# A change to a kernel

A Trainium2 kernel in raw Bass. Each change is traced through the code before it is run; then its result is given, and at the end why.

## The inputs

From the reference program:

~~~python
D_MODEL = 1024
BATCH = 1
SEQ = 128
DEPTH = 2
DEC_BATCH = 1
DEC_SEQ = 1024
PAST_LEN = 128
GRID_W = 64
N_MIXERS = 3
N_SC = len(range(0, DEPTH, N_MIXERS))
N_MLA = len(range(1, DEPTH, N_MIXERS))
N_HY = len(range(2, DEPTH, N_MIXERS))
D_FF = 4 * D_MODEL
MOD_CHUNKS = 6
EPS = 1e-6
N_HEADS = 16
QK_NOPE = 64
ROPE_DIM = 32
AXIS_ROPE = ROPE_DIM // 2
QK_DIM = QK_NOPE + ROPE_DIM
V_DIM = 64
Q_RANK = 384
KV_RANK = 256
ROPE_THETA = 10000.0
Q_BLOCK = 128
HY_EMB = 33
HY_BANDS = (HY_EMB - 1) // 2
HY_ORDER = 64
HY_TARGET = 1e-2
HY_FAST = 0.3
HY_SLOW = 1.5
kernel_name = 'hybrid_conv_mla_hyena_diffusion_step'
F32 = jnp.float32
~~~

The reference program's inputs, by name, type and shape:

~~~text
x_prompt: float32 [1, 128, 1024]
x_sample: float32 [1, 1024, 1024]
cache_ckv: float32 [1, 1, 128, 256]
cache_kpe: float32 [1, 1, 128, 32]
c: float32 [1, 1024]
c_ctx: float32 [1024]
norm1_g: float32 [2, 1024]
norm2_g: float32 [2, 1024]
mod_w: float32 [2, 1024, 6144]
mod_b: float32 [2, 6144]
mlp_w1: float32 [2, 1024, 4096]
mlp_w2: float32 [2, 4096, 1024]
sc_w_in: float32 [1, 1024, 3072]
sc_conv_w: float32 [1, 3, 1024]
sc_conv_b: float32 [1, 1024]
sc_w_out: float32 [1, 1024, 1024]
mla_w_dq: float32 [1, 1024, 384]
mla_q_norm_g: float32 [1, 384]
mla_w_uq: float32 [1, 384, 1536]
mla_w_dkv: float32 [1, 1024, 288]
mla_kv_norm_g: float32 [1, 256]
mla_w_ukv: float32 [1, 256, 2048]
mla_qn_g: float32 [1, 96]
mla_kn_g: float32 [1, 96]
mla_w_o: float32 [1, 1024, 1024]
hy_w_in: float32 [0, 1024, 3072]
hy_conv_w: float32 [0, 3, 3072]
hy_conv_b: float32 [0, 3072]
hy_f_w0: float32 [0, 33, 64]
hy_f_b0: float32 [0, 64]
hy_f_w1: float32 [0, 64, 64]
hy_f_b1: float32 [0, 64]
hy_f_w2: float32 [0, 64, 64]
hy_f_b2: float32 [0, 64]
hy_f_w3: float32 [0, 64, 2048]
hy_sin_freq: float32 [0, 64]
hy_bias: float32 [0, 1024]
hy_w_out: float32 [0, 1024, 1024]
~~~

## The kernel

This version passes the check below. Parts that the changes do not touch are left out, as marked.

~~~python
from contextlib import ExitStack
import concourse.bass as bass
from concourse import mybir
from concourse.alu_op_type import AluOpType as ALU
ACT = mybir.ActivationFunctionType
AX_X = mybir.AxisListType.X
F32 = mybir.dt.float32
F32R = mybir.dt.float32r
ds = bass.ds
P = 128
D = 1024
KT = D // P
NS, NP = 1024, 128
N = NS + NP
NT = N // P
TB = 384
BANK = 512
FF = 4 * D
HT = 4
CHUNKS = FF // (HT * P)
MODS = 6 * KT
FIRST_MODS = 2 * KT
MOD_SLOTS = 8
EPS = 1e-6
HEADS, NOPE, ROPE, QK, VD = 16, 64, 32, 96, 64
QR, KVR = 384, 256
QT, CT = QR // P, KVR // P
# ... lines 28 to 34 left out
WSLOT = 1024
LAYERS = 2
# ... lines 37 to 46 left out
MLP_BLOCKS = CHUNKS * BLOCKS_CHUNK
# ... lines 48 to 50 left out
B_LAT = B_MLP0 + MLP_BLOCKS
B_ATT = B_LAT + QT + CT + 1
# ... lines 53 to 62 left out
def block_dmas(b):
    if B_ATT <= b <= B_WO:
        return 3 if (b - B_ATT) % 2 == 0 else 2
    return 1
def block_words(b):
    if B_ATT <= b < B_WO:
        return QT * 2 * QK + CT * 2 * NOPE if (b - B_ATT) % 2 == 0 else CT * 2 * VD
    return WSLOT
def raw_loaded(b):
    return 16 * sum(block_dmas(k) for k in range(b % 2, b + 1, 2))
def block_stages(b):
    if B_ATT <= b < B_WO:
        return 0
    for start in (B_MLP0, B_MLP1):
        if start <= b < start + MLP_BLOCKS:
            return 1 if (b - start) % BLOCKS_CHUNK < HT else 2
    return 1
NORM_STAGES = {B_IN: 1, B_MLP0: 1, B_LAT: 1, B_ATT: 2, B_MLP1: 1}
# ... lines 81 to 85 left out
def attention_released(b):
    p, odd = divmod(b - B_ATT, 2)
# ... lines 88 to 90 left out
class Place:
    def __init__(self, **at):
        self.at, self.step, self.i = dict(at), {}, None
    def enter(self, i, **step):
        self.i, self.step, self.entered = i, step, dict(self.at)
    def leave(self, turns):
        for k, n in self.step.items():
            assert self.at[k] - self.entered[k] == n, (k, self.at[k] - self.entered[k], n)
            self.at[k] = self.entered[k] + n * turns
        for k in self.at:
            assert k in self.step or self.at[k] == self.entered[k], k
        self.i, self.step = None, {}
    def count(self, key, back=0, f=lambda n: n):
        n = self.at[key] - back
        v = f(n)
        if self.i is None or not self.step.get(key):
            return v
        return self.i * (f(n + self.step[key]) - v) + v
def build(nc, T, outs):
    y_prompt, y_sample, new_ckv, new_kpe = outs
    with ExitStack() as ctx:
        def sem(name):
            return ctx.enter_context(nc.semaphore(name))
# ... lines 114 to 124 left out
        ones = new("ones", [P, P])
        trig = new("trig", [P, 2, NT, ROPE])
        eps = new("eps", [P, 1])
# ... lines 128 to 130 left out
        cond = new("cond", [P, KT, 2])
        cond_tmp = new("cond_tmp", [P, KT, 2])
        gain = new("gain", [P, 4, KT, 2])
        rstd = new("rstd", [P, N])
# ... lines 135 to 142 left out
        w_raw = [new(f"w_raw{s}", [P, WSLOT]) for s in range(2)]
        w_hi = [new(f"w_hi{s}", [P, WSLOT], F32R) for s in range(2)]
        w_lo = [new(f"w_lo{s}", [P, WSLOT], F32R) for s in range(2)]
        G0 = cursor[0]
        v32 = new("v32", [P, KT, N])
        hid_hi = at("hid_hi", [P, HT, N], F32R, G0)
        hid_lo = at("hid_lo", [P, HT, N], F32R, G0 + HT * N * 4)
        mod_first = at("mod_first", [P, MOD_SLOTS, WSLOT], F32, G0)
# ... lines 151 to 159 left out
        x_in = at("x_in", [P, NT, D], F32, H0)
        vec_in = at("vec_in", [P, 2, P], F32, H0 + NT * D * 4)
        y_out = at("y_out", [P, NT, D], F32, H0)
# ... lines 163 to 168 left out
        mod_raw = [new(f"mod_raw{s}", [P, WSLOT]) for s in range(2)]
        TW = N + 4
        tmp = [new(f"tmp{s}", [P, TW]) for s in range(4)]
# ... lines 172 to 183 left out
        for s in range(PR):
            p32.append(new(f"p32_{s}", [P, BANK]))
            p_lo.append(at(f"p_lo{s}", [P, BANK], F32R, cursor[0] - BANK * 4))
            p_hi.append(new(f"p_hi{s}", [P, BANK], F32R))
        sums = new("sums", [P, N])
# ... lines 189 to 193 left out
        ps = nc.alloc_psum_tensor("ps", [P, 8 * BANK], F32)
        def bank(k, n=BANK):
            return ps[:, k * BANK:k * BANK + n]
        def stage_ps(s):
            return ps[:, 3 * (s % 2) * BANK:3 * (s % 2 + 1) * BANK].rearrange("p (t n) -> p t n", t=3)[:, :, 0:TB]
        def parts(s, tile):
            v = stage_ps(s)
# ... lines 201 to 206 stand in the diff
            return k % 3 * BANK
        def pv_ps(g, rows_, n):
            return ps[rows_, (5 + g % 3) * BANK:(5 + g % 3) * BANK + n]
        SEGS = ((0, NS, 0), (NS, N, 1))
        w_loaded = [sem(f"w_loaded{s}") for s in range(2)]
        m_loaded = [sem(f"m_loaded{s}") for s in range(2)]
        mf_loaded = [sem(f"mf_loaded{s}") for s in range(MOD_SLOTS)]
        x_loaded = [sem(f"x_loaded{s}") for s in range(3)]
        w_hi_done = sem("w_hi_done")
# ... lines 216 to 221 stand in the diff
        gains_in = sem("gains_in")
        vec_loaded = sem("vec_loaded")
        turn_mm = sem("turn_mm")
        turn_out = sem("turn_out")
        cond_act = sem("cond_act")
        cond_ready = sem("cond_ready")
# ... lines 228 to 233 left out
        h_lo_done = sem("h_lo_done")
# ... lines 235 to 271 left out
        def _(sp):
            L = Place(b=0, m=FIRST_MODS)
            def load(*pieces):
                s = L.at["b"] % 2
                for piece in pieces:
                    sp.lower_ap_dma(piece[3])
                if L.i is not None or L.at["b"] >= 2:
                    sp.wait_ge(w_lo_done, L.count("b", 1))
                for off, kt, n, src in pieces:
                    dst = w_raw[s][:, off:off + kt * n].rearrange("p (k n) -> p k n", k=kt)
                    sp.dma_start(dst, src).then_inc(w_loaded[s], 16)
                L.at["b"] += 1
            def load_mod(l, col):
                s = L.at["m"] % 2
# ... lines 286 to 292 stand in the diff
            for name, src in (("norm1_g", T["norm1_g"].rearrange("l (m p) -> (l m) p", p=P)),
                              ("norm2_g", T["norm2_g"].rearrange("l (m p) -> (l m) p", p=P)),
                              ("conv_w", T["sc_conv_w"].rearrange("l w (m p) -> (l w m) p", p=P)),
                              ("conv_b", T["sc_conv_b"].rearrange("l (m p) -> (l m) p", p=P)),
# ... lines 297 to 301 left out
                sp.dma_start(vec_in[a:z, 1, :], src).then_inc(vec_loaded, 16)
            sp.dma_start(ident[:, :], T["ident"]).then_inc(const_in, 16)
            xs = T["x_sample"][0].rearrange("(t p) n -> p t n", p=P)
            for g in range(2):
                sp.dma_start(x_in[:, 4 * g:4 * g + 4, :], xs[:, 4 * g:4 * g + 4, :]).then_inc(x_loaded[g], 16)
            sp.dma_start(x_in[:, NS // P, :], T["x_prompt"][0]).then_inc(x_loaded[2], 16)
            for m in range(FIRST_MODS):
                if m >= MOD_SLOTS:
                    sp.wait_ge(mod_mm, m - MOD_SLOTS + 1)
                sp.dma_start(mod_first[:, m % MOD_SLOTS, :].rearrange("p (k n) -> p k n", k=KT),
                             mod_v[0][:, :, m * P:(m + 1) * P]).then_inc(mf_loaded[m % MOD_SLOTS], 16)
            sp.dma_start(trig[:, :, :, :], T["trig"]).then_inc(gains_in, 16)
            sp.dma_start(kpe[:, CACHE_K, :], T["cache_kpe"][0, 0]).then_inc(gains_in, 16)
            sp.dma_start(g_q[:, :], T["mla_qn_g"].to_broadcast([P, QK])).then_inc(gains_in, 16)
            sp.dma_start(g_k[:, :], T["mla_kn_g"].to_broadcast([P, QK])).then_inc(gains_in, 16)
            def load_in(f, m):
                for k, part in enumerate((1, 2, 0)):
                    load((0, KT, P, win_v[:, :, ds(f * P + part * D, P)]))
                    load_mod(0, m * P + k * P)
            load_in(0, FIRST_MODS)
            load_in(1, FIRST_MODS + 3)
            with sp.Fori(1, KT // 2) as i:
                L.enter(i - 1, b=6, m=6)
                for f in range(2):
                    load_in(i * 2 + f, i * 6 + (FIRST_MODS + 3 * f))
                L.leave(KT // 2 - 1)
            with sp.Fori(0, KT // 2) as i:
                L.enter(i, b=2, m=2)
# ... lines 330 to 332 left out
                L.leave(KT // 2)
            def load_mlp(l, mods):
                with sp.Fori(0, CHUNKS) as c:
                    L.enter(c, b=2 * HT, m=6 if mods else 0)
                    for k in range(2 * HT):
                        if k < HT:
                            load((0, KT, P, w1_v[l][:, :, ds(c * HT * P + k * P, P)]))
                        else:
                            load((0, HT, 2 * P, w2_v[l][:, ds(c * HT, HT), (k - HT) * 2 * P:(k - HT + 1) * 2 * P]))
                        if mods and k < 6:
                            load_mod(1, c * 6 * P + k * P)
                    L.leave(CHUNKS)
            load_mlp(0, True)
            if LAYERS > 1:
                for col in (0, P):
                    load((0, KT, P, dq_v[:, :, col:col + P]))
                sp.wait_ge(stage_done, stages_through(B_LAT - 1))
                sp.dma_start(cache_in[:, :], T["cache_ckv"][0, 0]).then_inc(cache_loaded, 16)
# ... lines 351 to 353 left out
                with sp.Fori(0, PAIRS) as p:
                    L.enter(p, b=2)
# ... lines 356 to 359 left out
                    L.leave(PAIRS)
                load(*[(a * P, z - a, P, wo_v[:, a:z, 0:P]) for a, z in ((0, 3), (3, 6), (6, KT))])
                load((0, KT, P, wo_v[:, :, P:2 * P]))
                sp.wait_ge(sums_used, 3 + 3 * PAIRS)
                sp.dma_start(x[:, :, :], x_dram).then_inc(x_back, 16)
                with sp.Fori(1, KT // 2) as i:
                    L.enter(i - 1, b=2)
                    for j in range(2):
                        load((0, KT, P, wo_v[:, :, ds(i * 2 * P + j * P, P)]))
                    L.leave(KT // 2 - 1)
                load_mlp(1, False)
            for t in range(NT):
                sp.wait_ge(turn_out, TURNS - 2 * NT + 2 * t + 2)
                dst = y_prompt[0] if t == NT - 1 else y_sample[0, t * P:(t + 1) * P, :]
                sp.dma_start(dst, y_out[:, t, :]).then_inc(y_stored, 16)
# ... lines 375 to 384 stand in the diff
                pool.tensor_tensor(w_lo[s][:, 0:words], w_raw[s][:, 0:words], w_hi[s][:, 0:words].bitcast(F32),
                                   ALU.subtract).then_inc(w_lo_done, 1)
                L.at["b"] += 1
            def split_pairs(n):
                with pool.Fori(0, n) as i:
                    L.enter(i, b=2)
                    split_lo()
                    split_lo()
                    L.leave(n)
            def p_low(head, j):
                n = NP if j == STEPS - 1 else BANK
                s = (head * STEPS + j) % PR
                pool.wait_ge(p_hi_done, A.count("j", -1))
# ... lines 398 to 404 stand in the diff
                done = {}
                for part, value, signal in ((v_hi[:, :, VD:2 * VD], 1.0, p_free), (v_lo[:, :, VD:2 * VD], 0.0, p_free),
                                            (qT_lo[0][QK:QROWS, :], 0.0, p_free),
                                            (qT_lo[1][QK:QROWS, :], 0.0, arena_ready),
# ... lines 409 to 414 left out
                split_lo(block_words(B_ATT))
                split_lo(block_words(B_ATT + 1))
                split_lo(block_words(B_ATT))
                with pool.Fori(0, PAIRS - 1) as p:
                    L.enter(p, b=2)
                    A.enter(p, j=2 * STEPS)
                    for head in range(2):
                        for j in range(STEPS):
                            p_low(head, j)
                            if j == SPLIT_AT:
                                split_lo(block_words(B_ATT + 1) if head == 0 else WSLOT)
                    A.leave(PAIRS - 1)
                    L.leave(PAIRS - 1)
# ... lines 428 to 430 left out
                split_lo()
                split_pairs((B_END - B_WO - 2) // 2)
        @block.scalar
        def _(act):
            L = Place(b=0, s=2, hid=0)
            C = dict(sq=0, acc=0, t=0, h=0)
            A = Place(j=0, u=0, r=0, p=0)
            def split_hi(words=WSLOT):
# ... lines 439 to 441 left out
                if B_ATT <= b - 2 < B_WO:
                    act.wait_ge(unit_done, L.count("b", 2, attention_released))
                elif L.i is not None or b >= 2:
# ... lines 445 to 447 left out
            def rms(src, n, width):
                for j in range(n):
                    before = C["acc"] + (max(j - 2, 1) if j >= 2 else 0)
                    if before:
                        act.wait_ge(acc_done, before)
                    act.activation(tmp[j % 2][:, 0:N], src(j), ACT.Square, scale=width ** -0.5).then_inc(sq_done, 1)
                C["acc"] += n - 1
# ... lines 455 to 463 stand in the diff
                    for a, z, c in SEGS:
                        ins = act.activation(h_hi[:, j, a:z], tmp[j % 2][:, a:z], ACT.Identity,
                                             bias=mod[:, shift + j, c:c + 1])
                    ins.then_inc(h_hi_done, 1)
                    C["t"] += 1
# ... lines 469 to 471 left out
            def out_blocks(apart=False):
# ... lines 473 to 479 left out
                with act.Fori(0, n) as i:
                    L.enter(i, b=2, s=2)
                    two()
                    L.leave(n)
            def chunk(last=False):
                for k in range(2 * HT):
                    if not (last and k == 2 * HT - 1):
                        split_hi()
                    if k < HT:
                        act.wait_ge(stage_done, L.count("s", 1))
                        act.activation(cols3(tmp[0][:, 0:N]), stage_ps(L.at["s"]), ACT.Relu).then_inc(relu_done, 1)
                        L.at["s"] += 1
                        act.wait_ge(stage_free, L.count("s"))
                        act.activation(hid_hi[:, k, :], tmp[1][:, 0:N], ACT.Copy).then_inc(hid_hi_done, 1)
# ... lines 494 to 496 left out
            def mlp(last=False):
                n = CHUNKS - 1 if last else CHUNKS
                with act.Fori(0, n) as c:
                    L.enter(c, b=2 * HT, s=3 * HT, hid=HT)
                    chunk()
                    L.leave(n)
                if last:
                    chunk(True)
            act.wait_ge(turn_out, 2)
            for k, name in enumerate(("c", "c_ctx")):
                a, z = VEC[name]
# ... lines 508 to 515 stand in the diff
                    if k % 3 == 0:
                        act.wait_ge(stage_done, L.count("s", 1))
                        act.wait_ge(stage_free, L.count("s"))
                        act.activation(cols3(tmp[0][:, 0:N]), stage_ps(L.at["s"]), ACT.Copy).then_inc(stage_free, 1)
                    L.at["s"] += 1
            with act.Fori(0, KT // 2) as i:
                L.enter(i, b=6, s=6)
                in_blocks()
                L.leave(KT // 2)
            act.wait_ge(stage_free, L.at["s"])
            split_rows(v32)
            out_blocks()
            norm(0, 1)
            mlp(last=LAYERS == 1)
            if LAYERS > 1:
                norm(1, 0)
                for k in range(QT + CT + 1):
                    split_hi(block_words(L.at["b"]))
                    L.at["s"] += 1
                    if k == 0:
                        act.wait_ge(h_lo_done, 4 * KT)
                        act.dma_start(x_dram, x[:, :, :]).then_inc(x_spilled, 16)
                act.wait_ge(stage_free, L.at["s"])
                rms(lambda j: ql[:, j, :], QT, QR)
# ... lines 540 to 543 left out
                rms(lambda j: ckv[:, j, 0:N], CT, KVR)
# ... lines 545 to 555 left out
                def v_units(k):
                    for a, z in groups(KTILES, 4):
                        b0 = unit_ps(k)
                        unit_high(v_cols(v_hi, a, z), ps[:, b0:b0 + (z - a) * 2 * VD].rearrange(
                            "p (t h n) -> p t h n", h=2, n=VD))
                        k += 1
                def turn_units(k, s):
                    for dst, tiles in ((qT_hi[s], NT), (kT_hi[s], KTILES)):
                        for a, z in groups(tiles, 4):
                            b0 = unit_ps(k)
                            unit_high(dst[0:QK, a * P:z * P], ps[0:QK, b0:b0 + (z - a) * P])
                            k += 1
                def token_rstd():
                    act.wait_ge(ssq_done, A.count("r", -1))
                    act.activation(r_tok[:, :], ssq[:, :], ACT.Sqrt, bias=eps[:, 0:1]).then_inc(r_root, 1)
                    A.at["r"] += 1
                def step(head, j):
                    n = NP if j == STEPS - 1 else BANK
# ... lines 574 to 581 left out
                def output(head, qb, p):
                    n = NP if qb == 2 else BANK
                    g = head * 3 + qb
                    to, of = (slice(h * VD, h * VD + VD) for h in (head, 1 - head))
                    cols = slice(qb * BANK, qb * BANK + n)
# ... lines 587 to 591 left out
                    act.activation(sums[to, cols], pv_ps(g, of, n), ACT.Copy).then_inc(o_free, 1)
                def pair(last, p):
                    for pos in range(2 * STEPS):
# ... lines 595 to 609 left out
                        if j == SPLIT_AT and not last:
                            split_hi(block_words(B_ATT + 1) if head == 0 else WSLOT)
# ... lines 612 to 618 left out
                split_hi(block_words(B_ATT + 1))
# ... lines 620 to 622 left out
                split_hi(block_words(B_ATT))
                A.at["u"] += U_MAX
                with act.Fori(0, PAIRS - 1) as p:
                    L.enter(p, b=2)
                    A.enter(p, j=2 * STEPS, u=U_PAIR, r=1, p=1)
                    pair(False, p)
                    A.leave(PAIRS - 1)
                    L.leave(PAIRS - 1)
# ... lines 631 to 634 left out
                norm(1, 1)
                mlp(last=True)
        @block.tensor
        def _(pe):
            L = Place(b=0, s=2, m=0, hid=0)
            C = dict(turn=0, acc=0, h=0)
            def three(outs, k, first, last, lhs, rhs):
                ins = None
                for n, (a, b) in enumerate(((0, 0), (0, 1), (1, 0))):
# ... lines 644 to 646 left out
            def stage(w0, tiles, src, ready=None):
                s, slot = L.at["s"], L.at["b"] % 2
                pe.wait_ge(stage_free, L.count("s", 1))
# ... lines 650 to 662 left out
                weights()
                stage(lambda k: k * P, KT, (h_hi, h_lo), ready)
                L.at["b"] += 1
            def h_ready(base):
                return lambda k: pe.wait_ge(h_lo_done, base + k + 1)
# ... lines 668 to 683 stand in the diff
                    pe.wait_ge(turn_out, out_free)
                for k, (src, rows_) in enumerate(pieces):
                    ins = pe.transpose(ps[:, b * BANK + k * P:b * BANK + k * P + rows_], src, ident[0:rows_, 0:rows_])
                ins.then_inc(turn_mm, 1)
                C["turn"] += 1
            def sum_squares(n):
# ... lines 690 to 696 stand in the diff
                L.at["s"] += 1
            def mlp(mods):
                hb = C["h"]
                with pe.Fori(0, CHUNKS) as c:
                    L.enter(c, b=2 * HT, s=3 * HT, m=6 if mods else 0, hid=HT)
                    for k in range(2 * HT):
                        if k < HT:
                            h_block(h_ready(hb) if k == 0 else None)
                        else:
                            weights()
                            for half in range(2):
                                def hid_ready(t):
                                    pe.wait_ge(hid_lo_done, L.count("hid", -t - 1))
                                stage(lambda t: t * 2 * P + half * P, HT, (hid_hi, hid_lo),
                                      hid_ready if k == HT and half == 0 else None)
                            L.at["b"] += 1
                        if mods and k < 6:
                            mod_next()
                    L.at["hid"] += HT
                    L.leave(CHUNKS)
            pe.wait_ge(vec_loaded, 16 * 9)
            pe.wait_ge(const_in, 16)
            turn([(vec_in[0:2 * MODS, 0, :], 2 * MODS)], 0)
            turn([(vec_in[0:VROWS, 1, :], VROWS)], 0)
            for t in range(NT):
                pe.wait_ge(x_loaded[t // 4], 16)
                for g in range(2):
# ... lines 724 to 733 stand in the diff
                    h_block(h_ready(0) if k == 0 else None)
                    mod_next()
                L.leave(KT // 2)
            C["h"] = KT
            def out_blocks(mods):
                with pe.Fori(0, KT // 2) as i:
                    L.enter(i, b=2, s=2, m=2 if mods else 0)
                    for k in range(2):
                        h_block(h_ready(C["h"]) if k == 0 else None)
                        if mods:
                            mod_next()
                    L.leave(KT // 2)
                C["h"] += KT
            out_blocks(True)
            sum_squares(KT)
            mlp(True)
            C["h"] += KT
            if LAYERS > 1:
                sum_squares(KT)
# ... lines 753 to 755 left out
                pe.wait_ge(mod_done, 2 * MODS)
                pe.wait_ge(cache_loaded, 16)
                turn([(cache_in[:, k * P:(k + 1) * P], P) for k in range(CT)], C["turn"] - 1)
                pe.wait_ge(stage_free, L.at["s"])
                for a, z in groups(NT, 4):
                    turn([(kpe_t[:, t * P:(t + 1) * P], P) for t in range(a, z)], C["turn"] - 1)
                sum_squares(QT)
                sum_squares(CT)
                pe.wait_ge(t_done, 3 * KT + QT + CT)
                turn([(ckv[:, k, NS:N], P) for k in range(CT)], C["turn"] - 1)
                A = Place(j=0, u=0, g=0, m=0, tok=0)
                C["h"] += QT + CT
                pe.wait_ge(h_lo_done, C["h"])
                pe.wait_ge(stage_free, L.at["s"])
                pe.wait_ge(arena_ready, 2)
                def unit(k):
                    back = 0 if k == 0 else 2
                    if A.i is not None or A.at["u"] > back:
# ... lines 774 to 778 left out
                def qk_units(k):
                    weights()
                    for a, z in groups(NT, 2):
                        b0 = unit(k)
                        for t in range(a, z):
                            out = ps[:, b0 + (t - a) * 2 * QK:b0 + (t - a + 1) * 2 * QK]
# ... lines 785 to 792 left out
                def kv_units(k, slot, w0):
                    for a, z in groups(KTILES, 4):
                        b0 = unit(k)
                        for t in range(a, z):
                            out = ps[:, b0 + (t - a) * 2 * VD:b0 + (t - a + 1) * 2 * VD].rearrange(
# ... lines 798 to 807 left out
                def turn_units(k, head):
                    pe.wait_ge(tok_ready, A.count("tok"))
                    for src, tiles in ((q_tok, NT), (k_tok, KTILES)):
                        for a, z in groups(tiles, 4):
                            b0 = unit(k)
                            for t in range(a, z):
                                ins = pe.transpose(ps[0:QK, b0 + (t - a) * P:b0 + (t - a + 1) * P],
# ... lines 815 to 817 left out
                def max_tile(s, t):
                    if t == 0:
                        pe.wait_ge(unit_free, A.count("u"))
                    if A.i is not None or A.at["m"] > 0:
                        pe.wait_ge(max_free, A.count("m"))
                    keys = [(PROMPT_K * P, P, 0)] if t == NT - 1 else [
                        (0, BANK, 0), (BANK, BANK, BANK), (CACHE_K * P, P, 2 * BANK)]
                    for c0, n, b0 in keys:
                        ins = pe.matmul(ps[:, b0:b0 + n], qT_hi[s][0:QK, t * P:(t + 1) * P],
# ... lines 827 to 829 left out
                def max_unit(k):
                    pe.wait_ge(max_free, A.count("m"))
                    b0 = unit(k)
                    unit_end(pe.transpose(ps[0:NT, b0:b0 + P], row_max[:, :], ident[:, :]))
# ... lines 834 to 897 left out
                with pe.Fori(0, PAIRS - 1) as p:
                    L.enter(p, b=2)
                    A.enter(p, j=2 * STEPS, u=U_PAIR, g=6, m=2 * NT, tok=1)
                    pair(False)
                    A.leave(PAIRS - 1)
                    L.leave(PAIRS - 1)
                pair(True)
                out_blocks(False)
                sum_squares(KT)
                mlp(False)
            pe.wait_ge(stage_free, L.at["s"])
# ... lines 909 to 913 left out
        def _(dve):
            L = Place(b=0, s=2, m=0, hid=0)
            S = Place(n=0)
            C = dict(turn=0, sq=0, t=0, h=0, acc=0)
            def own(ins):
# ... lines 919 to 924 stand in the diff
                dve.tensor_scalar(mod[:, ds(index, 1), :].rearrange("p a c -> p (a c)"), bank(b, 2),
                                  mod_bias[:, ds(index, 1)], None, ALU.add).then_inc(mod_done, 1)
                L.at["m"] += 1
            def turn_out_(outs):
                b = 6 + C["turn"] % 2
                dve.wait_ge(turn_mm, C["turn"] + 1)
                ins = outs(b * BANK)
                ins.then_inc(turn_out, 1)
                C["turn"] += 1
            def add_squares(n):
                for j in range(1, n):
                    dve.wait_ge(sq_done, C["sq"] + j + 1)
                    a = tmp[0] if j == 1 else tmp[2]
                    dve.tensor_tensor(tmp[2][:, 0:N], a[:, 0:N], tmp[j % 2][:, 0:N], ALU.add).then_inc(acc_done, 1)
                    C["acc"] += 1
                    dve.wait_ge(acc_done, C["acc"])
                C["sq"] += n
            def root():
# ... lines 943 to 949 stand in the diff
                g0 = VEC["norm1_g" if which == 0 else "norm2_g"][0] + layer * KT
# ... lines 951 to 958 stand in the diff
                        dve.wait_ge(h_lo_done, C["h"])
                    for a, z, c in SEGS:
                        ins = dve.scalar_tensor_tensor(tmp[j % 2][:, a:z], x[:, j, a:z], gain[:, n, j, c:c + 1],
                                                       rstd[:, a:z], ALU.mult, ALU.mult)
                    ins.then_inc(t_done, 1)
                    C["t"] += 1
                scaled(0)
                for j in range(KT):
                    if j + 1 < KT:
                        scaled(j + 1)
                    C["h"] += 1
                    dve.wait_ge(t_done, C["t"] - (1 if j + 1 < KT else 0))
                    dve.wait_ge(h_hi_done, C["h"])
                    for a, z, c in SEGS:
                        ins = dve.scalar_tensor_tensor(h_lo[:, j, a:z], tmp[j % 2][:, a:z],
                                                       mod[:, shift + j, c:c + 1], h_hi[:, j, a:z].bitcast(F32),
                                                       ALU.add, ALU.subtract)
                    ins.then_inc(h_lo_done, 1)
            def low_rows(dst, src, hi, n):
                for j in range(n):
                    C["h"] += 1
                    dve.wait_ge(h_hi_done, C["h"])
                    dve.tensor_tensor(dst[:, j, :], src[:, j, :], hi[:, j, :].bitcast(F32),
                                      ALU.subtract).then_inc(h_lo_done, 1)
            def residual(j, gate):
                dve.wait_ge(stage_done, L.count("s", 1))
                dve.wait_ge(stage_free, L.count("s"))
                tile = x[:, ds(j, 1), :].rearrange("p a n -> p (a n)")
                for v, xt, c in parts(L.at["s"], tile):
                    ins = dve.scalar_tensor_tensor(xt, v, mod[:, ds(gate, 1), c:c + 1].rearrange("p a c -> p (a c)"), xt,
                                                   ALU.mult, ALU.add)
                ins.then_inc(stage_free, 1)
                L.at["s"] += 1
            def out_blocks(layer, mods):
# ... lines 993 to 1007 stand in the diff
                            if k == 0:
                                dve.wait_ge(stage_free, L.count("s"))
                            else:
                                dve.wait_ge(hid_lo_done, L.count("hid"))
                            dve.scalar_tensor_tensor(cols3(tmp[1][:, 0:N]), stage_ps(L.at["s"]), 0.0,
                                                     cols3(tmp[0][:, 0:N]), ALU.max, ALU.mult).then_inc(stage_free, 1)
                            L.at["s"] += 1
                            dve.wait_ge(stage_free, L.count("s"))
                            dve.wait_ge(hid_hi_done, L.count("hid", -1))
                            dve.tensor_tensor(hid_lo[:, k, :], tmp[1][:, 0:N], hid_hi[:, k, :].bitcast(F32),
                                              ALU.subtract).then_inc(hid_lo_done, 1)
                            L.at["hid"] += 1
                        else:
                            for half in range(2):
                                j = (k - HT) * 2 + half
                                residual(j, gate + j)
                        if mods and k < 6:
                            mod_out(c * 6 + (MODS + k))
                    L.leave(CHUNKS)
            turn_out_(lambda b: dve.tensor_copy(mod_bias[:, :], ps[:, b:b + 2 * MODS]))
            turn_out_(lambda b: dve.tensor_copy(vec[:, :], ps[:, b:b + VROWS]))
            dve.wait_ge(cond_act, 1)
            own(dve.tensor_scalar(cond_tmp[:, :, :], cond_tmp[:, :, :], 1.0, None, ALU.add))
            own(dve.reciprocal(cond_tmp[:, :, :], cond_tmp[:, :, :]))
            for k, name in enumerate(("c", "c_ctx")):
                a, z = VEC[name]
                ins = dve.tensor_tensor(cond[:, :, k], cond_tmp[:, :, k], vec[:, a:z], ALU.mult)
            ins.then_inc(cond_ready, 1)
            for t in range(NT):
# ... lines 1037 to 1045 stand in the diff
                ins = dve.memset(pad[:, c:c + 1], 0.0)
            own(ins)
            taps, bias0 = VEC["conv_w"][0], VEC["conv_b"][0]
            W2 = N + 2
            with dve.Fori(0, KT // 2) as i:
# ... lines 1051 to 1058 stand in the diff
                           pad[:, 1 + 2 * TB:1 + NS], pad[:, NS + 3:N + 3]]
                    for o, (v, g, _) in zip(dst, parts(L.at["s"], tmp[0])):
                        ins = dve.tensor_tensor(o, v, g, ALU.mult)
# ... lines 1062 to 1067 stand in the diff
                                          vec[:, ds(i * 2 + (bias0 + f), 1)], ALU.mult, ALU.add))
                    for w in (1, 2):
                        own(dve.scalar_tensor_tensor(tmp[2][:, 0:W2], pad[:, w:w + W2], col[w], tmp[2][:, 0:W2],
                                                     ALU.mult, ALU.add))
                    dve.wait_ge(stage_done, L.count("s", 1))
                    out = v32[:, ds(i * 2 + f, 1), :].rearrange("p a n -> p (a n)")
                    cv = [tmp[2][:, 0:2 * TB].rearrange("p (t n) -> p t n", t=2), tmp[2][:, 2 * TB:NS],
                          tmp[2][:, NS + 2:W2]]
                    for c, (v, o, _) in zip(cv, parts(L.at["s"], out)):
                        ins = dve.tensor_tensor(o, v, c, ALU.mult)
                    ins.then_inc(stage_free, 1)
                    L.at["s"] += 1
                    mod_out(i * 6 + (FIRST_MODS + 3 * f + 2))
                S.leave(KT // 2)
                L.leave(KT // 2)
            low_rows(h_lo, v32, h_hi, KT)
            out_blocks(0, True)
            norm(0, 1)
            mlp(0, True)
            if LAYERS > 1:
                norm(1, 0)
                for dst in [ql[:, j, :] for j in range(QT)] + [ckv[:, j, 0:N] for j in range(CT)] + [kpe_t[:, :]]:
                    dve.wait_ge(stage_done, L.at["s"] - 1)
                    dve.tensor_copy(cols3(dst), stage_ps(L.at["s"])).then_inc(stage_free, 1)
                    L.at["s"] += 1
                turn_out_(lambda b: dve.tensor_copy(ckv[:, :, N:KEYS], ps[:, b:b + CT * P].rearrange(
                    "p (k n) -> p k n", k=CT)))
                for a, z in groups(NT, 4):
                    turn_out_(lambda b: dve.tensor_copy(kpe[:, a:z, :], ps[:, b:b + (z - a) * P].rearrange(
                        "p (k n) -> p k n", k=z - a)[:, :, P - ROPE:P]))
                def latent_norm(t, n, cols, g0, hi, lo):
                    add_squares(n)
                    root()
                    for j in range(n):
                        dve.scalar_tensor_tensor(t[:, j, 0:N], t[:, j, 0:N], vec[:, g0 + j:g0 + j + 1], rstd[:, :],
                                                 ALU.mult, ALU.mult).then_inc(t_done, 1)
# ... lines 1104 to 1108 left out
                turn_out_(lambda b: dve.tensor_copy(ckv_out[:, :], ps[:, b:b + KVR]))
# ... lines 1110 to 1113 left out
                def gains(g, tiles):
                    return g[:, NOPE:QK].unsqueeze(1).to_broadcast([P, tiles, ROPE])
                dve.tensor_tensor(rot_cos[:, :, :], trig[:, 0, :, :], gains(g_q, NT), ALU.mult)
                for s in range(2):
                    ins = dve.tensor_tensor(halves(rot_sin[:, :, :])[:, :, :, s, :], halves(trig[:, 1, :, :])[:, :, :, s, :],
                                            halves(gains(g_q, NT))[:, :, :, 1 - s, :], ALU.mult)
                dve.tensor_tensor(g_qk[:, :], g_q[:, 0:NOPE], g_k[:, 0:NOPE], ALU.mult)
                own(dve.tensor_tensor(kpe_rot[:, :, :], kpe[:, :, :], gains(g_k, KTILES), ALU.mult))
                dve.tensor_tensor(rot_a[:, :, :], kpe_rot[:, 0:NT, :], trig[:, 0, :, :], ALU.mult)
                for s in range(2):
                    ins = dve.tensor_tensor(halves(rot_b[:, :, :])[:, :, :, s, :],
                                            halves(kpe_rot[:, 0:NT, :])[:, :, :, 1 - s, :],
                                            halves(trig[:, 1, :, :])[:, :, :, s, :], ALU.mult)
                own(ins)
                own(dve.tensor_tensor(kpe_rot[:, 0:NT, :], rot_a[:, :, :], rot_b[:, :, :], ALU.add))
                dve.wait_ge(arena_ready, 2)
                for t in range(KTILES):
                    ins = dve.tensor_tensor_reduce(junk[:, :, :].rearrange("p a n -> p (a n)")[:, t * ROPE:(t + 1) * ROPE],
                                                   kpe[:, t, :], kpe[:, t, :], 1.0 / QK, 0.0, ALU.mult,
                                                   ALU.add, kpe_sq[:, t:t + 1])
                own(ins)
                dve.wait_ge(new_stored, 32)
                A = Place(j=0, u=0, g=0, m=0, r=0)
# ... lines 1137 to 1144 left out
                def v_units(k):
                    for a, z in groups(KTILES, 4):
                        b0 = unit_ps(k)
                        unit_low(v_cols(v_lo, a, z), ps[:, b0:b0 + (z - a) * 2 * VD].rearrange(
                            "p (t h n) -> p t h n", h=2, n=VD), v_cols(v_hi, a, z))
                        k += 1
                def turn_units(k, s):
                    for hi, lo, tiles in ((qT_hi[s], qT_lo[s], NT), (kT_hi[s], kT_lo[s], KTILES)):
                        for a, z in groups(tiles, 4):
                            b0 = unit_ps(k)
                            unit_low(lo[0:QK, a * P:z * P], ps[0:QK, b0:b0 + (z - a) * P], hi[0:QK, a * P:z * P])
                            k += 1
                def qk_units(k, before=None):
                    for i, (a, z) in enumerate(groups(NT, 2)):
                        if before is not None and i in (1, 3):
# ... lines 1160 to 1162 left out
                        unit_out(dve.tensor_copy(q_tok[:, a:z, :, :].rearrange("p t h n -> p (t h n)"),
                                                 ps[:, b0:b0 + (z - a) * 2 * QK]))
                        k += 1
                    if before is not None:
                        over_sums(2, before)
                    for a, z in groups(KTILES, 4):
                        dve.wait_ge(unit_done, A.count("u", -1))
                        b0 = unit_ps(k)
                        unit_out(dve.tensor_copy(k_tok[:, a:z, :, 0:NOPE], ps[:, b0:b0 + (z - a) * 2 * NOPE].rearrange(
                            "p (t h n) -> p t h n", h=2, n=NOPE)))
                        k += 1
                def squares(lo, hi):
                    for i in range(lo, min(hi, 2 * NT + 2 * KTILES)):
# ... lines 1176 to 1180 left out
                        ins = dve.tensor_tensor_reduce(junk[:, i - lo, 0:n], row, row, 1.0 / QK, 0.0, ALU.mult, ALU.add,
                                                       ssq[:, i:i + 1])
                    own(ins)
                def squares_end():
                    k = ssq[:, 2 * NT:].rearrange("p (t h) -> p t h", h=2)
                    dve.tensor_tensor(k, k, kpe_sq[:, :].unsqueeze(2).to_broadcast([P, KTILES, 2]),
                                      ALU.add).then_inc(ssq_done, 1)
                def rotate_and_scale():
                    for h in range(2):
                        qr = q_tok[:, :, h, NOPE:QK]
                        dve.tensor_tensor(rot_a[:, :, :], qr, rot_cos[:, :, :], ALU.mult)
                        for s in range(2):
                            ins = dve.tensor_tensor(halves(rot_b[:, :, :])[:, :, :, s, :], halves(qr)[:, :, :, 1 - s, :],
                                                    halves(rot_sin[:, :, :])[:, :, :, s, :], ALU.mult)
                        own(ins)
                        own(dve.tensor_tensor(qr, rot_a[:, :, :], rot_b[:, :, :], ALU.add))
                    kn = k_tok[:, :, :, 0:NOPE].rearrange("p t h n -> p (t h) n")
                    own(dve.tensor_tensor(kn, kn, g_qk[:, :].unsqueeze(1).to_broadcast([P, 2 * KTILES, NOPE]), ALU.mult))
# ... lines 1199 to 1202 left out
                    dve.tensor_tensor(q, q, r_tok[:, 0:2 * NT].unsqueeze(2).to_broadcast([P, 2 * NT, QK]), ALU.mult)
# ... lines 1204 to 1210 left out
                def max_out(t):
                    n = NP if t == NT - 1 else NS + P
                    dve.wait_ge(max_mm, A.count("m", -1))
                    dve.tensor_reduce(row_max[:, t:t + 1], ps[:, 0:n], AX_X, ALU.max).then_inc(max_free, 1)
# ... lines 1215 to 1222 left out
                def over_sums(qb, p):
# ... lines 1224 to 1227 left out
                    dve.tensor_tensor(o, o, sums[:, cols], ALU.mult).then_inc(sums_used, 1)
# ... lines 1229 to 1252 left out
                for qb in range(3):
                    dve.memset(sums[:, qb * BANK:min((qb + 1) * BANK, N)], 1.0).then_inc(sums_used, 1)
# ... lines 1255 to 1280 left out
            dve.wait_ge(stage_free, L.at["s"])
# ... lines 1282 to 1323 left out
~~~

## The check

Each version is built for the chip and then run in the instruction-level simulator with its race detector on. The run must end, and the outputs must be finite and agree with the reference within bounds. A version can fail by a data race, a semaphore race, a deadlock, NaN or inf, wrong values, a read of memory that it has not written, or a refusal by the build. The simulator fills memory that was never written with NaN and refuses most reads of bytes that still belong to an earlier tile.

## Change 1, to the kernel above

~~~diff
--- before.py
+++ after.py
@@ -201,6 +201,8 @@
             return [(v[:, 0:2, :], tile[:, 0:2 * TB].rearrange("p (t n) -> p t n", t=2), 0),
                     (v[:, 2, 0:NS - 2 * TB], tile[:, 2 * TB:NS], 0),
                     (v[:, 2, NS - 2 * TB:TB], tile[:, NS:N], 1)]
+        mod_prod = tmp[3][:, 0:WSLOT]
+        mod_part = rstd[:, 0:2 * P].rearrange("p (c n) -> p c n", c=2)
         def cols3(tile):
             return tile.rearrange("p (t n) -> p t n", t=3)
         def unit_ps(k):
@@ -216,6 +218,8 @@
         w_lo_done = sem("w_lo_done")
         mod_mm = sem("mod_mm")
         mod_done = sem("mod_done")
+        mod_product = sem("mod_product")
+        mod_reduced = sem("mod_reduced")
         stage_done = sem("stage_done")
         stage_free = sem("stage_free")
         const_in = sem("const_in")
@@ -286,7 +290,7 @@
                 src = mod_v[l][:, :, ds(col, P)]
                 sp.lower_ap_dma(src)
                 if L.i is not None or L.at["m"] >= FIRST_MODS + 2:
-                    sp.wait_ge(mod_mm, L.count("m", 1))
+                    sp.wait_ge(mod_reduced, L.count("m", FIRST_MODS))
                 sp.dma_start(mod_raw[s][:, :].rearrange("p (k n) -> p k n", k=KT), src).then_inc(m_loaded[s], 16)
                 L.at["m"] += 1
             sp.dma_start(vec_in[0:2 * MODS, 0, :], T["mod_b"].rearrange("l (m p) -> (l m) p", p=P)).then_inc(vec_loaded, 16)
@@ -375,10 +379,11 @@
             sp.wait_ge(y_stored, 16 * NT)
         @block.gpsimd
         def _(pool):
-            L = Place(b=0)
+            L = Place(b=0, m=FIRST_MODS)
             A = Place(j=0)
-            pool.memset(ones[:, :], 1.0).then_inc(stage_free, 1)
-            pool.memset(eps[:, :], EPS).then_inc(stage_free, 1)
+            pool.memset(ones[:, 0:P // 2], 1.0).then_inc(stage_free, 1)
+            pool.memset(ones[:, P // 2:P], 1.0).then_inc(stage_free, 1)
+            pool.memset(eps[:, :], EPS).then_inc(mod_reduced, 1)
             def split_lo(words=WSLOT):
                 s = L.at["b"] % 2
                 pool.wait_ge(w_hi_done, L.count("b", -1))
@@ -398,7 +403,29 @@
                 pool.tensor_tensor(p_lo[s][:, 0:n], p32[s][:, 0:n], p_hi[s][:, 0:n].bitcast(F32),
                                    ALU.subtract).then_inc(p_lo_done, 1)
                 A.at["j"] += 1
-            split_pairs((B_ATT if LAYERS > 1 else B_LAT) // 2)
+            def mod_products():
+                m = L.at["m"]
+                raw = mod_raw[m % 2][:, :].rearrange("p (k n) -> p k n", k=KT)
+                pool.wait_ge(m_loaded[m % 2], L.count("m", 0, lambda n: 16 * ((n - FIRST_MODS) // 2 + 1)))
+                pool.wait_ge(mod_reduced, L.count("m", FIRST_MODS - 1))
+                for c, out in enumerate((mod_prod.rearrange("p (k n) -> p k n", k=KT), raw)):
+                    ins = pool.tensor_tensor(out, raw, cond[:, :, c:c + 1].to_broadcast([P, KT, P]), ALU.mult)
+                ins.then_inc(mod_product, 1)
+                L.at["m"] += 1
+            def blocks(turns, n, mods):
+                with pool.Fori(0, turns) as i:
+                    L.enter(i, b=n, m=mods)
+                    for k in range(n):
+                        split_lo()
+                        if k < mods:
+                            mod_products()
+                    L.leave(turns)
+            pool.wait_ge(cond_ready, 1)
+            blocks(KT // 2, 6, 6)
+            blocks(KT // 2, 2, 2)
+            blocks(CHUNKS, 2 * HT, 6)
+            if LAYERS > 1:
+                split_pairs((B_ATT - B_LAT) // 2)
             if LAYERS > 1:
                 pool.wait_ge(h_lo_done, 4 * KT + QT + CT)
                 pool.wait_ge(x_spilled, 16)
@@ -455,9 +482,10 @@
                 act.wait_ge(stage_done, L.at["s"] - 1)
                 act.activation(cols3(rstd[:, :]), stage_ps(L.at["s"]), ACT.Sqrt, bias=eps[:, 0:1]).then_inc(stage_free, 1)
                 L.at["s"] += 1
-            def norm(layer, which):
-                act.wait_ge(stage_free, L.at["s"])
-                rms(lambda j: x[:, j, :], KT, D)
+            def norm(layer, which, sums=True):
+                if sums:
+                    act.wait_ge(stage_free, L.at["s"])
+                    rms(lambda j: x[:, j, :], KT, D)
                 shift = layer * MODS + 3 * which * KT
                 for j in range(KT):
                     act.wait_ge(t_done, C["t"] + 1)
@@ -508,8 +536,9 @@
                 ins = act.activation(cond_tmp[:, :, k], vec[:, a:z], ACT.Exp, scale=-1.0)
             ins.then_inc(cond_act, 1)
             act.wait_ge(turn_out, 2 + 2 * NT)
+            rms(lambda j: x[:, j, :], KT, D)
             split_hi()
-            norm(0, 0)
+            norm(0, 0, False)
             def in_blocks():
                 for k in range(6):
                     split_hi()
@@ -668,16 +697,21 @@
             def mod_tile(raw, loaded, count):
                 b = 6 + L.at["m"] % 2
                 pe.wait_ge(loaded, count)
-                if L.i is not None or L.at["m"] >= 2:
-                    pe.wait_ge(mod_done, L.count("m", 1))
+                if L.at["m"] >= 2:
+                    pe.wait_ge(mod_done, L.at["m"] - 1)
                 for k in range(KT):
                     ins = pe.matmul(bank(b, 2), raw[:, k * P:(k + 1) * P], cond[:, k, :], start=k == 0, stop=k == KT - 1)
                 ins.then_inc(mod_mm, 1)
                 L.at["m"] += 1
             def mod_next():
-                m = L.at["m"]
-                mod_tile(mod_raw[m % 2], m_loaded[m % 2],
-                         L.count("m", 0, lambda n: 16 * ((n - FIRST_MODS) // 2 + 1)))
+                pe.wait_ge(mod_reduced, L.count("m", FIRST_MODS - 2))
+                pe.wait_ge(mod_done, L.count("m", 1))
+                b = 6 + L.at["m"] % 2
+                for c in range(2):
+                    ins = pe.matmul(ps[:, b * BANK + c:b * BANK + c + 1], mod_part[:, c, :], ones[:, 0:1],
+                                    start=True, stop=True)
+                ins.then_inc(mod_mm, 1)
+                L.at["m"] += 1
             def turn(pieces, out_free):
                 b = 6 + C["turn"] % 2
                 if out_free > 0:
@@ -690,7 +724,7 @@
                 s = L.at["s"]
                 C["acc"] += n - 1
                 pe.wait_ge(acc_done, C["acc"])
-                pe.wait_ge(stage_free, s - 1)
+                pe.wait_ge(stage_free, max(s - 1, 2))
                 for t in range(3):
                     ins = pe.matmul(stage_ps(s)[:, t, :], ones[:, :], tmp[2][:, t * TB:(t + 1) * TB], start=True, stop=True)
                 ins.then_inc(stage_done, 1)
@@ -724,10 +758,9 @@
                     turn([(x_in[:, t, (4 * g + k) * P:(4 * g + k + 1) * P], P) for k in range(4)], C["turn"] - 1)
             pe.wait_ge(cond_ready, 1)
             pe.wait_ge(turn_out, C["turn"])
+            sum_squares(KT)
             for m in range(FIRST_MODS):
                 mod_tile(mod_first[:, m % MOD_SLOTS, :], mf_loaded[m % MOD_SLOTS], 16 * (m // MOD_SLOTS + 1))
-            pe.wait_ge(stage_free, 2)
-            sum_squares(KT)
             with pe.Fori(0, KT // 2) as i:
                 L.enter(i, b=6, s=6, m=6)
                 for k in range(6):
@@ -919,6 +952,12 @@
                 ins.then_inc(dve_self, 1)
                 S.at["n"] += 1
                 dve.wait_ge(dve_self, S.count("n"))
+            def mod_reduce():
+                raw = mod_raw[L.at["m"] % 2][:, :]
+                dve.wait_ge(mod_product, L.count("m", FIRST_MODS - 1))
+                for c, prod in enumerate((mod_prod, raw)):
+                    ins = dve.tensor_reduce(mod_part[:, c, :], prod.rearrange("p (k n) -> p n k", k=KT), AX_X, ALU.add)
+                ins.then_inc(mod_reduced, 1)
             def mod_out(index):
                 dve.wait_ge(mod_mm, L.count("m", -1))
                 b = 6 + L.at["m"] % 2
@@ -943,7 +982,7 @@
                 L.at["s"] += 1
                 dve.wait_ge(stage_free, L.at["s"])
                 own(dve.reciprocal(rstd[:, :], rstd[:, :]))
-            def norm(layer, which):
+            def norm(layer, which, sums=True):
                 n = 2 * layer + which
                 scale = layer * MODS + (3 * which + 1) * KT
                 dve.wait_ge(mod_done, scale + KT)
@@ -951,8 +990,9 @@
                 gv = vec[:, g0:g0 + KT].unsqueeze(2).to_broadcast([P, KT, 2])
                 own(dve.scalar_tensor_tensor(gain[:, n, :, :], mod[:, scale:scale + KT, :], 1.0, gv,
                                              ALU.add, ALU.mult))
-                add_squares(KT)
-                root()
+                if sums:
+                    add_squares(KT)
+                    root()
                 shift = layer * MODS + 3 * which * KT
                 def scaled(j):
                     if C["h"]:
@@ -993,15 +1033,20 @@
                 with dve.Fori(0, KT // 2) as i:
                     L.enter(i, s=2, m=2 if mods else 0)
                     for k in range(2):
+                        if mods:
+                            mod_reduce()
                         residual(i * 2 + k, i * 2 + (layer * MODS + 2 * KT + k))
                         if mods:
                             mod_out(i * 2 + (5 * KT + k))
                     L.leave(KT // 2)
             def mlp(layer, mods):
                 gate = layer * MODS + 5 * KT
+                dve.wait_ge(h_lo_done, C["h"])
                 with dve.Fori(0, CHUNKS) as c:
                     L.enter(c, s=3 * HT, hid=HT, m=6 if mods else 0)
                     for k in range(2 * HT):
+                        if mods and k < 6:
+                            mod_reduce()
                         if k < HT:
                             dve.wait_ge(stage_done, L.count("s", 1))
                             dve.wait_ge(relu_done, L.count("hid", -1))
@@ -1037,9 +1082,11 @@
                 for g in range(2):
                     turn_out_(lambda b: dve.tensor_copy(x[:, 4 * g:4 * g + 4, t * P:(t + 1) * P],
                                                         ps[:, b:b + 4 * P].rearrange("p (k n) -> p k n", k=4)))
+            add_squares(KT)
+            root()
             for m in range(FIRST_MODS):
                 mod_out(m)
-            norm(0, 0)
+            norm(0, 0, False)
             pad = tmp[1]
             dve.wait_ge(h_lo_done, C["h"])
             for c in (0, NS + 1, NS + 2, N + 3):
@@ -1051,8 +1098,10 @@
                 L.enter(i, s=6, m=6)
                 S.enter(i, n=6)
                 for f in range(2):
+                    mod_reduce()
                     L.at["s"] += 1
                     mod_out(i * 6 + (FIRST_MODS + 3 * f))
+                    mod_reduce()
                     dve.wait_ge(stage_done, L.count("s", 1))
                     dve.wait_ge(stage_free, L.count("s"))
                     dst = [pad[:, 1:1 + 2 * TB].rearrange("p (t n) -> p t n", t=2),
@@ -1062,6 +1111,7 @@
                     ins.then_inc(stage_free, 1)
                     L.at["s"] += 1
                     mod_out(i * 6 + (FIRST_MODS + 3 * f + 1))
+                    mod_reduce()
                     dve.wait_ge(stage_free, L.count("s"))
                     col = [vec[:, ds(i * 2 + (taps + w * KT + f), 1)] for w in range(3)]
                     own(dve.tensor_scalar(tmp[2][:, 0:W2], pad[:, 0:W2], col[0],
~~~

### Trace

1. Hunks in order.
- Names: `mod_prod` is 1024 columns of `tmp[3]` (TW = 1156). `mod_part` is `rstd[:, 0:256]`.
- Semaphores: `mod_product` and `mod_reduced` are added.
- SP `load_mod`: its wait moves from `mod_mm` to `mod_reduced`.
- Pool start: `ones` is set in two halves, each adding 1 to `stage_free`. `eps` now adds 1 to `mod_reduced`.
- Pool: `mod_products` and `blocks` replace the first `split_pairs`.
- ACT: `norm` gets `sums`, and `rms` is called before `split_hi` for the first norm.
- PE: `mod_next` becomes two matmuls of `mod_part` by `ones[:, 0:1]`. `sum_squares` waits `max(s - 1, 2)` and moves ahead of the first mod tiles.
- DVE: `mod_reduce` is added. The first `add_squares` and `root` come before `mod_out`. `mlp` gains a wait on `h_lo_done`.

2. Pool totals. Mods: 16 + 4·6 + 4·2 + 8·6 = 96 = 2·MODS. Blocks: 24 + 8 + 64 = 96, which is B_LAT. The rest is `(B_ATT - B_LAT) // 2` = 3 pairs, for QT + CT + 1 = 6 blocks. No block is lost or repeated.

3. Values of `mod_reduced`. It is 1 after the `eps` memset and 2 after the reduce for m=16.
- Pool at m=16 waits 16 - 15 = 1. At m=17 it waits 2, so `mod_prod` is free by then. At m=95 it waits 80, meaning 79 reduces (16..94).
- SP at m=18 waits 2, so slot 0 has been reduced.
- PE at m=16 waits 2, so `mod_part` is ready.
- Could DVE's increment meet Pool's wait for 1 in place of the `eps` one? The first reduce waits `mod_product` ≥ 1, which Pool gives only after passing that wait. Different engines increment, yet the order is fixed.

4. Reuse of `mod_part`. The reduce for m=17 overwrites what PE reads for m=16. In the in loop, `mod_out(i * 6 + (FIRST_MODS + 3 * f))` stands between the two reduces and waits `mod_mm` ≥ 17, which the second matmul raises. The same alternation holds in `out_blocks` and `mlp`: a `mod_out` follows every reduce. At a turn's end (k=5 in `mlp`), `mod_out` also precedes the next turn's reduce.

5. `rstd` as a norm operand.
- After the first norm, `dve.wait_ge(h_lo_done, C["h"])` stands before the in loop, so the `scaled` reads are over. `mlp` has the same line new.
- After `out_blocks`, ACT's Sqrt rewrites `rstd` behind `stage_done` of `sum_squares`. PE raises that after its last `mod_next`, and the Trainium skill (TensorE: Matmul & The Clock Gate) says matmuls complete in program order. Both the DVE write and the PE read are therefore behind it.

6. Products in place. Pool's first product reads `raw` into `mod_prod`, and the second writes `raw` onto itself. Each core serves its own 16 partitions in order, with no partition crossed. Only the second product increments. The operands are SBUF fp32, with `cond` broadcast, legal for Pool, and `pool.wait_ge(cond_ready, 1)` covers `cond`. The reduce views `(k n) -> p n k`, 8 values summed to 128 outputs, twice. Other users of `tmp[3]` in omitted lines cannot be seen; the printed ones touch 0 to 2.

7. PE `mod_next`. The output is columns 0 and 1 of bank 6 or 7. The second `start=True` clears bits and leaves data, so column 0 stays. Lhs is [128,128] and rhs is [128,1], giving the sum over partitions of each of the 128 outputs. `mod_done` ≥ m - 1 frees the bank from m-2. The sum equals the old product.

8. Order at the first norm. ACT runs `rms` (8 squares), DVE `add_squares`, then PE `sum_squares` with s=2: `stage_free` ≥ max(1, 2) = 2. Next ACT waits `stage_done` ≥ 1, does the Sqrt, and `stage_free` becomes 3. DVE `root` then waits 3. PE proceeds to the 16 mod tiles, and DVE drains them with `mod_out`. `norm(0, 0, False)` waits `mod_done` ≥ 16. No cycle appears. SP's load for m=19 needs reduce 17, which needs PE's block 0, already loaded.

9. Who orders `ones`? Both halves count in `stage_free`, PE waits for 2, and no other increment can come earlier: the next is ACT's Sqrt, itself behind PE. `ones` is covered.

10. Who orders `eps` before its first read? It is read by `act.activation(cols3(rstd[:, :]), stage_ps(L.at["s"]), ACT.Sqrt, bias=eps[:, 0:1])`. Its writer is `pool.memset(eps[:, :], EPS).then_inc(mod_reduced, 1)`, the third Pool memset. Before the change, that memset was the second `stage_free` increment, and both ACT's `act.wait_ge(stage_free, L.at["s"])` and PE's wait for 2 covered it. Now the ACT path to the Sqrt is:
- `turn_out` ≥ 2 and ≥ 20, from DVE behind PE transposes behind DMAs;
- `acc_done`, from DVE;
- `stage_done` ≥ 1, from PE, behind `stage_free` ≥ 2 and `acc_done`.

The two `stage_free` increments come from the `ones` halves, both ahead of the `eps` memset in Pool's queue. Completion of the second half says nothing of the third memset.

11. Could another edge reach ACT? Waits on `mod_reduced` exist in SP's `load_mod` (m ≥ 18), Pool's `mod_products` and PE's `mod_next`, which stands after `sum_squares`. None feeds the first Sqrt. DVE waits on nothing from Pool before `root`. `split_hi`, whose waits are partly omitted, now stands after `rms`, so it cannot help either. The body of `rms` is printed whole between the kernel and the diff, with no wait on Pool. The write of `eps` and ACT's first read are unordered. In time the memset would nearly always be long finished, so values would be right, but a race detector looks for an ordering edge.

12. Weighing. Slots, banks, totals and waits of the new product chain hold. The one fault is the lost edge from the `eps` memset to ACT's first Sqrt, present on every schedule as a missing ordering. Later Sqrts are behind PE's `mod_next` waits and are safe. The forecast is a data race on `eps`, reported at the first norm; the doubt left is whether the detector credits Pool's queue order.

Verdict before the run: it fails with a data race (chance of passing: 14 in 100).

### Result

The version failed with a data race.

~~~text
RaceCondition: Single-core race (core 0)
READ(eps_52) without proper synchronization with prior op WRITE(eps_52) which is Pool instruction #7, but this READ is only synchronized with Pool instructions through #6.
Prior Instruction I-658 :  PL Memset out=[dt.float32@eps_52_set:[[1, 128], [1, 1]]] mode=Const constant=897988541  update:S[mod_reduced]++1
Current Instruction I-1169 : ACT Activation wait:S[stage_done]>=1 out=[dt.float32@rstd_59_set:[[1152, 128], [1, 1152]]] in=[dt.float32@ps_set:[[4096, 128], [512, 3], [1, 384]], dt.float32@eps_52_set:[[1, 128], [1, 1]], 1, 0] func=ActivationFunctionType.Sqrt  update:S[stage_free]++1
~~~

## Trying a fix

Steps 10 and 11 found this. The message's WRITE is the `eps` memset, Pool instruction #7, which raises only `mod_reduced`; the READ is ACT's first Sqrt, whose `stage_done` >= 1 reaches Pool through #6, the second `ones` half. Issuing `eps` ahead of both halves puts it inside that reach.

~~~diff
--- before.py
+++ after.py
@@ -382,7 +382,7 @@
             L = Place(b=0, m=FIRST_MODS)
             A = Place(j=0)
+            pool.memset(eps[:, :], EPS).then_inc(mod_reduced, 1)
             pool.memset(ones[:, 0:P // 2], 1.0).then_inc(stage_free, 1)
             pool.memset(ones[:, P // 2:P], 1.0).then_inc(stage_free, 1)
-            pool.memset(eps[:, :], EPS).then_inc(mod_reduced, 1)
             def split_lo(words=WSLOT):
                 s = L.at["b"] % 2
~~~

PE's wait for `stage_free` >= 2 counts the last `ones` half, which now follows `eps` in Pool's queue, and `stage_done` carries that to ACT. Every total stays: `stage_free` starts at 2, `mod_reduced` at 1. No space or wait is added. The remaining risk is a fault that the stop at the first Sqrt hid in the product chain, for instance another user of `tmp[3]` in a left-out line. Chance of passing: 84 in 100.

The patched version passed the check.

The pass confirms that the first Sqrt is now ordered after the `eps` memset, and that the product chain hid no second fault in the simulator; the patched version was not run on a chip. The patch cures the fault: it reorders three memsets, adds no wait and gives up no part of the change. The forecast's doubt about `tmp[3]` rested on left-out lines. No other printed place needs mending.

## Why change 1 failed

The deciding rule, shown by the message and the code, is that a wait on an earlier Pool increment does not cover a later Pool write. In the original kernel the `eps` memset was the second `stage_free` increment, so a wait for 2 covered it. On a chip the order is equally absent, so a stale `eps` is possible; the long chain before the Sqrt makes it likely rare (not run).

The trace in hindsight. Steps 10 and 11 decided it and hold: the first lists ACT's waits before the Sqrt, the second rules out any `mod_reduced` wait on that path. The message settles the doubt of step 12: the detector credits Pool's queue only up to the instruction waited for, not to the one behind it. The patched version's run also supports steps 3 to 7 on the product chain in the simulator. Step 6 left uses of `tmp[3]` in omitted lines open, and step 11 did so for parts of `split_hi`; neither carried the verdict.

To carry over. When a setup write's increment moves to another semaphore, list each reader of that buffer and check that its waits still reach this write or, for a compute engine's write, a later compute instruction of the same engine (a later DMA on the same queue need not show that an earlier one has landed); a wait count that is still met may now cover only earlier writes.
